# A change to a kernel

A Trainium2 kernel in raw Bass. Each change is traced through the code before it is run; then its result is given, and at the end why.

## The inputs

From the reference program:

~~~python
D_MODEL = 1024
BATCH = 1
SEQ = 256
DEPTH = 2
BRANCH_WIDTH = 512
N_BRANCHES = 3
SWA_Q_HEADS = 8
SWA_KV_HEADS = 2
SWA_GROUP = SWA_Q_HEADS // SWA_KV_HEADS
SWA_HEAD_DIM = BRANCH_WIDTH // SWA_Q_HEADS
WINDOW = 128
N_BUCKETS = 32
MAX_DISTANCE = 128
CONV_CHANNELS = BRANCH_WIDTH
CONV_WIDTH = 31
MLA_HEADS = 8
MLA_Q_RANK = 256
MLA_KV_RANK = 128
MLA_NOPE_DIM = 64
MLA_ROPE_DIM = 32
MLA_V_DIM = BRANCH_WIDTH // MLA_HEADS
ROPE_THETA = 10000.0
Q_BLOCK = 128
D_FF = 4 * D_MODEL
EPS = 1e-6
NEG_INF = -1e30
IN_SPLIT_SIZES = (
    SWA_Q_HEADS * SWA_HEAD_DIM,
    SWA_KV_HEADS * SWA_HEAD_DIM,
    SWA_KV_HEADS * SWA_HEAD_DIM,
    2 * CONV_CHANNELS,
    MLA_Q_RANK,
    MLA_KV_RANK,
    MLA_ROPE_DIM,
    N_BRANCHES * D_MODEL,
)
IN_COLS = sum(IN_SPLIT_SIZES)
IN_SPLIT_POINTS = tuple(sum(IN_SPLIT_SIZES[: i + 1]) for i in range(len(IN_SPLIT_SIZES) - 1))
GRID_W = 64
CTX_LEN = 256
RET_HEADS = 4
RET_DK = 128
RET_DV = 128
RET_CHUNK = 128
NA_HEADS = 8
def setup_inputs(seed=0):
    out = dict(first_inputs(seed))
    for name, value in second_inputs(seed + 1).items():
        if name != "x":
            out[name + "_2"] = value
    return out
def setup_inputs(seed=0):
    import zlib
    import numpy as np
    out = dict(_drawn_inputs(seed))
    spreads = {}
    factors = {'swa_sinks': 7.705,
     'g_q_norm': 8.0,
     'g_kv_norm': 4.817,
     'b_dw': 2.871,
     'b_conv_ln': 5.753,
     'ctx_2': 3.421,
     'b_mod_2': 5.042,
     'ab_log_decay_2': 28.64,
     'ab_rpb_2': 64.0,
     'pool_scale_2': 5.812,
     'moe_b_r1_2': 40.706,
     'moe_b_r2_2': 46.406}
    for name, (base, spread) in spreads.items():
        noise = np.random.default_rng([zlib.crc32(name.encode()), seed]).standard_normal(out[name].shape)
        drawn = base * np.exp(spread * noise) if base else spread * noise
        out[name] = jnp.asarray(drawn.astype(out[name].dtype))
    for name, factor in factors.items():
        out[name] = (out[name] * factor).astype(out[name].dtype)
    return out
~~~

## The kernel

This version passes the check below. Parts that the changes do not touch are left out, as marked.

~~~python
from contextlib import ExitStack
import numpy as np
import concourse.bass as bass
from concourse import mybir
F32 = mybir.dt.float32
F32R = mybir.dt.float32r
I32 = mybir.dt.int32
ALU = mybir.AluOpType
ACT = mybir.ActivationFunctionType
AX = mybir.AxisListType
P = 128
T = 256
D = 1024
KT = D // P
LAYERS = 2
HEADS = 8
HD = 64
# ... lines 18 to 22 left out
CT = 4
QR, KVR = 256, 128
NOPE, ROPE = 64, 32
# ... lines 26 to 28 left out
GRID = 64
POOL_SIZES = (2, 4, 8, 16)
CW = 4096
RING = 4
# ... lines 33 to 53 left out
GROUP_OF = 4
TURNS = EXPERTS // GROUP_OF
SLOTS = 64
# ... lines 57 to 65 left out
def columns(spec):
    at, out = 0, {}
    for name, n in spec:
        out[name] = (at, at + n)
        at += n
    return out, at
# ... lines 72 to 77 left out
CONST, N_CONST = columns([
    ("ident", P), ("ones", P), ("mask_cur", P), ("mask_prev", P), ("lower", P),
    ("swap64", P), ("before", P), ("slot_no", SLOTS), ("full", MAX_ROUNDS), ("na_mask", GRID), ("rope_freq", 1), ("rope_sign", 1), ("sum4", 2), ("left_f", 2), ("left_b", 2),
# ... lines 81 to 90 left out
def shape_constants():
# ... lines 92 to 101 left out
    put("before", p[:, None] < p[None, :])
    put("slot_no", np.arange(SLOTS)[None, :])
    put("full", SLOTS * np.arange(MAX_ROUNDS)[None, :])
# ... lines 105 to 140 left out
class Signals:
    def __init__(self, nc, stack, counted):
        self.nc, self.stack, self.counted = nc, stack, counted
        self.sems, self.count, self.at = {}, {}, {}
        self.engine, self.owner = None, {}
    def sem(self, kind):
        if kind not in self.sems:
            self.sems[kind] = self.stack.enter_context(self.nc.semaphore(kind))
        return self.sems[kind]
    def give(self, ins, kind, *key):
        assert self.owner.setdefault(kind, self.engine) == self.engine, f"{kind}: one engine raises a semaphore"
        self.count[kind] = self.count.get(kind, 0) + 1
        if key:
            self.at[(kind, *key)] = (kind, self.count[kind])
        ins.then_inc(self.sem(kind), 1)
        return self.count[kind]
    def note(self, event, kind, value):
        self.at[event] = (kind, value)
    def of(self, *event):
        if self.counted:
            return self.counted[event]
        return self.at.get(event, ("not_counted_yet", 1))
# ... lines 163 to 168 stand in the diff
        return self.count.get(kind, 0)
def two_blocks_kernel(nc, stream, experts, tokens, ctx_tokens, params, consts, consts2, pool_counts, positions,
                      na_bias, out, counted):
    stack = ExitStack()
    with stack:
# ... lines 174 to 180 stand in the diff
        ring = whole["ring"]
# ... lines 182 to 188 stand in the diff
        small = sb("small", [P, 384])
        par = sb("par", [P, N_PARAM])
        con = sb("con", [P, N_CONST])
        pos_i = sb("pos_i", [P, T + 2], I32)
        banks = [stack.enter_context(nc.psum_tensor(f"bank{i}", [P, 512], F32)) for i in range(4)]
        sums = [stack.enter_context(nc.psum_tensor(f"sums{i}", [P, 512], F32)) for i in range(4)]
# ... lines 195 to 197 left out
        def cst(name, i=0, n=None):
            a, b = CONST[name]
            return con[:, a + i:(b if n is None else a + i + n)]
        ident, ones = cst("ident"), cst("ones")
        def carve(tensor, spec):
            at, views = 0, {}
            for name, *dims in spec:
                n = int(np.prod(dims))
                v = tensor[:, at:at + n]
                if len(dims) > 1:
                    v = v.rearrange("p (a b) -> p a b", a=dims[0])
                views[name] = v
                at += n
            return views
        A = carve(arena, [("qa", 4, T), ("ka", T), ("va", 2, P), ("cq", 2, T), ("ckv", T), ("qn", 4, T),
# ... lines 213 to 216 left out
        HI = carve(split["arena"], [("up", 2, CW // 2), ("down", 2, CW // 2)])
        B = carve(arena, [("rq", 4, T), ("rk", 4, T), ("rv", 2, 512), ("nq", 4, T), ("nk", 4, T),
                          ("nv", 2, 512), ("rg", 4, T), ("rkc", 2, 512), ("rvc", 2, 512), ("nkc", 4, T),
                          ("nvc", 2, 512), ("yn", 4, T), ("con2", N_CONST2)])
        PL = carve(arena, [("pad", 1, T + 16), ("lvl", 2, T + 16), ("z", KT, T), ("counts", 4, T)])
# ... lines 222 to 231 stand in the diff
        expert_slots = [ring[:, 0, :], ring[:, 1, :], ring[:, 2, :], arena[:, 4096:8192], arena[:, 8192:12288], ring[:, 3, :]]
        weight_of = smax[:, 0, 0:64].rearrange("p (t e) -> p t e", t=2)
        member = smax[:, 0, 64:128].rearrange("p (t e) -> p t e", t=2)
        rank = smax[:, 0, 128:192].rearrange("p (t e) -> p t e", t=2)
        rounds_i = sb("rounds", [P, 2], I32)
        hid = smax
# ... lines 238 to 245 left out
        mod = [sb(f"mod{i}", [P, 48, 2]) for i in range(2)]
        loggam = small[:, 0:8]
        cond = sb("cond", [P, KT, 32])
        block = stack.enter_context(nc.Block())
        fills = {"n": 0, "free": [None] * 4}
        def bank_of(*fill):
            kind_bank = S.of("bank", *fill)
            return banks[kind_bank[1] % 4]
        def open_bank(pe, *fill):
            b = fills["n"] % 4
            last = fills["free"][b]
            if last is not None:
                S.wait(pe, "read", *last)
# ... lines 259 to 261 left out
            return banks[b]
        def filled(ins, *fill):
            S.give(ins, "filled", *fill)
        def take(eng, *fill):
            S.wait(eng, "filled", *fill)
            return bank_of(*fill)
        def read(kind, value, *fill):
            S.note(("read", *fill), kind, value)
        @block.sync
        def _(sp):
            S.engine = "sync"
            def load_chunk(n, frees=None):
                if n >= RING:
                    S.wait(sp, "chunk_used", n - RING)
                if n == C_POOL:
                    S.wait(sp, "moe_summed", 0)
                sp.dma_start(ring[:, n % RING, :], stream[n]).then_inc(S.sem(f"slot_landed{n % RING}"), 16)
            def load_experts(i):
                def turn(it, turn_no, first=False):
                    for q in range(EXPERT_CHUNKS * GROUP_OF):
# ... lines 282 to 286 left out
                        if not first or e >= 2:
                            sp.wait_ge(S.sem(f"moe{i}_{FREED_BY[t]}"), it * 4 + (e - 1))
                        n = i * EXPERTS * EXPERT_CHUNKS + q
                        src = experts[bass.ds(turn_no * 12 + n, 1), :, :].rearrange("a p c -> p (a c)")
                        sp.dma_start(expert_slots[q % EXPERT_RING], src)\
                          .then_inc(S.sem(f"moe{i}_landed{q % EXPERT_RING}"), 16)
# ... lines 293 to 303 left out
            sp.dma_start(con[:, :], consts).then_inc(S.sem("consts_landed"), 16)
# ... lines 305 to 307 left out
            while n < N_CHUNKS:
                mlp = [l for l in range(LAYERS) if n == chunk_mlp(l) + RING]
                if n == C_POOL:
                    load_experts(0)
                if mlp:
                    kind, done = S.of("mlp_done_base", mlp[0])
                    with sp.Fori(0, MLP_CHUNKS // 4 - 1) as i:
                        for j in range(4):
                            sp.wait_ge(S.sem("mlp_chunk_done"), i * 4 + (done + j + 1))
                            src = stream[bass.ds(i * 4 + (n + j), 1), :, :].rearrange("a p c -> p (a c)")
                            sp.dma_start(ring[:, (n + j) % RING, :], src)\
                              .then_inc(S.sem(f"slot_landed{(n + j) % RING}"), 16)
                    n += MLP_CHUNKS - RING
# ... lines 321 to 328 left out
        def _(pool):
# ... lines 330 to 337 left out
            pool.dma_start(scratch[:, :, :], ctx_tokens).then_inc(S.sem("ctx_landed"), 16)
# ... lines 339 to 343 left out
        def _(pe):
            S.engine = "tensor"
            def chunk(n):
                pe.wait_ge(S.sem(f"slot_landed{n % RING}"), 16 * (n // RING + 1))
# ... lines 348 to 493 left out
            def banks_free():
                for b in range(4):
                    if fills["free"][b] is not None:
                        S.wait(pe, "read", *fills["free"][b])
# ... lines 498 to 647 left out
            for d in range(2):
                bank = open_bank(pe, "state", d)
                for hd in range(RET):
                    S.wait(pe, "keys_decayed", d, hd)
                    kd = smax[:, (4 * d + hd) % 6, 0:2 * P].rearrange("p (t c) -> p t c", t=2)
# ... lines 653 to 667 left out
            for i in range(2):
                bank = open_bank(pe, "ret", i)
                for j in range(2):
# ... lines 671 to 675 left out
                    at = smax[:, 2 + hd, :]
                    mm = product(bank[:, j * T:(j + 1) * T],
                                 [(B["rv"][:, t, hd * P:(hd + 1) * P], at[:, t * T:(t + 1) * T]) for t in range(2)]
                                 + [(W2["state"][:, 4 * d + hd, :], W2["qd"][:, 4 * d + hd, :]) for d in range(2)])
                filled(mm, "ret", i)
            for what, src in (("sum", lambda hd: B["rkc"].rearrange("p a (b t) -> p (a b) t", b=2)[:, hd, :]),
                              ("sum2", lambda hd: scratch[:, hd, :])):
# ... lines 683 to 702 left out
            def na_turn(u):
                S.wait(pe, "probs", "na", u)
                bank = open_bank(pe, "t", "na", u)
                for i in range(4):
                    mm = transposed(bank[:, i * P:(i + 1) * P], smax[:, u % 4, i * P:(i + 1) * P])
                filled(mm, "t", "na", u)
            def na_weigh(u):
# ... lines 710 to 712 left out
                pT = smax[:, 4 + u % 2, :]
                mm = product(sums[u // 4][a:a + HD, t * P:(t + 1) * P],
# ... lines 715 to 727 left out
            to_model(lambda k: (B["rg"] if k < 4 else B["yn"])[:, k % 4, :], lambda half: C_ABOUT + half,
                     [("ret_ready", 0), ("y_ready", "na")], "ab_out")
            def layer_norm_sums(i, s):
                S.wait(pe, "added", i, s)
                over_features(lambda j, k: x[:, k, :], [KT], "sum", "post", i, s)
                over_features(lambda j, k: scratch[:, k, :], [KT], "sum2", "post", i, s, squares_of=("post", i, s))
            def moe(i):
# ... lines 735 to 740 left out
                for t in range(2):
                    for half in range(2):
                        bank = open_bank(pe, "rows", i, t, half)
                        for k in range(4):
                            mm = transposed(bank[:, k * P:(k + 1) * P], h[:, 4 * half + k, t * P:(t + 1) * P])
                        filled(mm, "rows", i, t, half)
                zero_sums("x_added", 1, "mlp") if i == 0 else zero_sums("added", 0, 1)
                S.wait(pe, "members", i)
                bank = open_bank(pe, "rank", i)
# ... lines 750 to 756 stand in the diff
                def give(ins, kind):
                    ins.then_inc(S.sem(f"moe{i}_{kind}"), 1)
                def landed(it, q):
                    raised(f"landed{q % EXPERT_RING}", it, 16 * (q // EXPERT_RING + 1), 32)
                    return expert_slots[q % EXPERT_RING]
# ... lines 762 to 769 stand in the diff
                        raised("gather_kept", it, 4, 4)
                    for c in range(2):
                        w = landed(it, 3 * e + c).rearrange("p (k c) -> p k c", k=4)
                        for kk in range(4):
                            k = 4 * c + kk
                            for half in range(2):
                                mm = pe.matmul(banks[0][64 * half:64 * half + 64, :],
                                               gathered[buf][:, k, e * SLOTS:(e + 1) * SLOTS],
                                               w[:, kk, 512 * half:512 * half + 512], start=(k == 0), stop=(k == KT - 1))
                        give(mm, FREED_BY[c])
                def turn(it, e, buf):
                    raised("hidden", it, e + 1, 4)
                    for j in range(2):
                        transposed(banks[1][:, j * P:(j + 1) * P], M["hidden"][:, j * P:(j + 1) * P])
                    for t in range(2):
                        mm = transposed(banks[1][:, T + t * P:T + (t + 1) * P],
                                        weighted_at[buf][:, t, 2 * e * SLOTS:2 * (e + 1) * SLOTS])
                    give(mm, "turn_done")
                def down(it, e):
                    raised("turned", it, e + 1, 4)
                    w = landed(it, 3 * e + 2).rearrange("p (k c) -> p k c", k=4)
                    for k in range(4):
                        at = (k % 2) * P + (k // 2) * 64
                        for half in range(2):
                            mm = pe.matmul(banks[2][64 * half:64 * half + 64, :], M["turned"][:, e % 2, at:at + 64],
# ... lines 795 to 804 stand in the diff
                        if not last:
                            if e == 0:
                                raised("placed", it, 2, 1)
                            raised("gather_kept", it, 4 + e, 4)
                            gather(1 - buf, e, banks[3])
                        turn(it, e, buf)
                        raised("y_kept", it, e + 1, 4)
                        spread((e + 1) % 2)
                        down(it, e)
                rounds = rounds_of(pe, i)
                with pe.Fori(0, rounds) as rnd:
                    raised("placed", rnd, 1, TURNS)
                    for j in range(4):
                        gather(0, j, banks[3 - j])
# ... lines 819 to 823 left out
                pe.wait_ge(S.sem(f"moe{i}_y_kept"), rounds * EXPERTS + 1)
                spread(1)
                for b in range(4):
                    mm = pe.matmul(sums[b][:, :], S_zero, con[:, 0:512], start=False, stop=True, skip_group_check=True)
# ... lines 828 to 831 left out
            moe(0)
# ... lines 833 to 841 left out
            used_with(C_POOL, *S.at[("filled", "pool", 3)])
            layer_norm_sums(1, 0)
            moe(1)
            layer_norm_sums(1, 1)
        @block.scalar
        def _(act):
            S.engine = "scalar"
            def done(ins, *fill):
                read("act_read", S.give(ins, "act_read"), *fill)
# ... lines 851 to 853 left out
            def copy_out(dst, src, kind, key, fill, scale=None):
                bank = take(act, *fill)
                ins = act.activation(dst, src(bank), ACT.Copy, scale=1.0 if scale is None else scale)
                read(kind, S.give(ins, kind, *key), *fill)
            def first_steps():
# ... lines 859 to 866 left out
                act.activation(A["sin"], scratch[:, 0, :], ACT.Sin)
                S.give(act.activation(A["cos"], scratch[:, 1, :], ACT.Sin, bias=float(np.pi / 2)), "rope_tables", 0)
            def copy_mod(l, c):
                bank = sums[c % 2]
# ... lines 871 to 875 left out
                S.give(act.activation(A["mod_rows"][:, c % 2, :], bank[:, :], ACT.Copy), "mod_copied", l, c)
            def softmax_exps(l, u):
                S.wait(act, "row_max", l, u)
                st = u % 4 * 8
                act.activation(smax[:, u % 4, 0:P], smax[:, u % 4, 0:P], ACT.Exp,
                               bias=small[:, 48 + st:49 + st], accum_out=small[:, 50 + st:51 + st])
                ins = act.activation(smax[:, u % 4, P:3 * P], smax[:, u % 4, P:3 * P], ACT.Exp,
                                     bias=small[:, 49 + st:50 + st], accum_out=small[:, 51 + st:52 + st])
# ... lines 884 to 889 left out
            def turned(l, u, n):
                bank = take(act, "t", l, u)
                if u >= 2:
                    S.wait(act, *weighed(l, u - 2))
                ins = act.activation(smax[:, 4 + u % 2, 0:n], bank[:, 0:n], ACT.Copy)
                read("probs_turned", S.give(ins, "probs_turned", l, u), "t", l, u)
# ... lines 896 to 899 left out
            def tanh_gates(l, pair):
                g = pair - 10
                bank = take(act, "in", l, pair)
                dst = gates[:, 2 * g:2 * g + 2, :].rearrange("p a b -> p (a b)")
                ins = act.activation(dst, bank[:, :], ACT.Tanh, scale=0.5)
                read("gates_ready", S.give(ins, "gates_ready", l, pair), "in", l, pair)
            def block_1(l):
# ... lines 907 to 954 left out
                for j in range(CT):
                    S.wait(act, "conv_normed", l, j)
                    ins = act.activation(A["conv"][:, j, :], scratch[:, j, :], ACT.Silu,
                                         scale=prm("g_conv", l * CT + j), bias=prm("b_conv", l * CT + j))
# ... lines 959 to 965 left out
                fb, hb, rb = S.of("mlp_filled_base", l)[1], S.of("mlp_hidden_base", l)[1], S.base("relued")
                db, wb = S.of("mlp_done_base", l)[1], S.base("mlp_high")
                S.note(("relued_base", l), "relued", rb)
                S.note(("mlp_high_base", l), "mlp_high", wb)
                def high(i, j, part):
                    slot = (n0 + j) % RING
                    act.wait_ge(S.sem(f"slot_landed{slot}"), i * 16 + 16 * ((n0 + j) // RING + 1))
                    if j or not isinstance(i, int) or i:
                        act.wait_ge(S.sem("filled" if part == 0 else "mlp_chunk_done"),
                                    i * 4 + ((fb if part == 0 else db) + j - 1))
                    act.activation(HI[("up", "down")[part]][:, j % 2, :], ring[:, slot, 2048 * part:2048 * part + 2048],
                                   ACT.Copy).then_inc(S.sem("mlp_high"), 1)
                def step(i, last=False):
                    for j in range(4):
# ... lines 980 to 984 left out
                        act.activation(hid[:, j % 2, :], banks[j][:, :], ACT.Relu).then_inc(S.sem("relued"), 1)
# ... lines 986 to 995 left out
            def attended(l, pair):
                y = A["yc"] if pair < 4 else A["ya"]
                kind = "y_ready" if pair == 7 else "y_kept"
                copy_out(y[:, pair % 4, :], lambda b: b[:, 0:T], kind,
                         ("window", l) if pair == 7 else (l, pair), ("y", l, pair))
            def stat_glu(j):
                return smax[:, 0, (j % 2) * T:(j % 2 + 1) * T]
# ... lines 1003 to 1011 left out
            for d, name in enumerate(("dec_f", "dec_b")):
                for hd in range(RET):
                    ins = act.activation(W2["qd"][:, 4 * d + hd, :], cst2(name), ACT.Exp,
                                         scale=loggam[:, 4 * d + hd:4 * d + hd + 1])
            S.give(ins, "query_decays", 0)
            for d, name in enumerate(("left_f", "left_b")):
                for hd in range(RET):
                    ins = act.activation(small[:, 96 + 2 * (4 * d + hd):98 + 2 * (4 * d + hd)], cst(name), ACT.Exp,
                                         scale=loggam[:, 4 * d + hd:4 * d + hd + 1])
            S.give(ins, "key_decays", 0)
            def keep(name, tiles=2, scale=None):
                for i in range(tiles):
# ... lines 1024 to 1026 left out
                    copy_out(dst, lambda b: b[:, :], "projected", (name, i), (name, i), scale)
# ... lines 1028 to 1035 left out
            keep("rq", scale=float(P) ** -0.5)
            for d in range(2):
                copy_out(W2["state"][:, 4 * d:4 * d + 4, :].rearrange("p a b -> p (a b)"), lambda b: b[:, :],
                         "states_kept", (d,), ("state", d))
            for i in range(2):
                bank = take(act, "rg", i)
                ins = act.activation(B["rg"][:, 2 * i:2 * i + 2, :].rearrange("p a b -> p (a b)"), bank[:, :], ACT.Silu)
                read("projected", S.give(ins, "projected", "rg", i), "rg", i)
            keep("nq")
            for i in range(2):
                copy_out(B["rkc"][:, i, :], lambda b: b[:, :], "retained", (i,), ("ret", i))
            for i in range(2):
                S.wait(act, "variance", "head", i)
                S.give(act.activation(smax[:, 2 + i, :], smax[:, 2 + i, :], ACT.Sqrt), "root", "head", i)
            for u in range(16 + 3):
                if u < 16:
                    S.wait(act, "row_max", "na", u)
                    st = u % 4 * 8
                    ins = act.activation(smax[:, u % 4, :], smax[:, u % 4, :], ACT.Exp,
                                         bias=small[:, 48 + st:49 + st], accum_out=small[:, 50 + st:51 + st])
                    S.give(ins, "exps", "na", u)
                if 2 <= u < 18:
                    turned("na", u - 2, 512)
                if u >= 3 and (u - 3) % 4 == 3:
                    pair = (u - 3) // 4
                    S.wait(act, "filled", "y", "na", pair)
                    ins = act.activation(B["yn"][:, pair, :], sums[pair][:, 0:T], ACT.Copy)
                    if pair == 3:
                        S.give(ins, "y_ready", "na")
# ... lines 1065 to 1072 stand in the diff
                S.give(act.activation(small[:, 8:10], small[:, 8:10], ACT.Exp), "top_exps", i)
                def load_up(turn_no, e):
                    q = EXPERT_CHUNKS * e + 1
                    n = i * EXPERTS * EXPERT_CHUNKS + q
                    src = experts[bass.ds(turn_no * 12 + n, 1), :, :].rearrange("a p c -> p (a c)")
                    act.dma_start(expert_slots[q % EXPERT_RING], src)\
                       .then_inc(S.sem(f"moe{i}_landed{q % EXPERT_RING}"), 16)
                def turn(it, g, last=False):
                    for e in range(GROUP_OF):
                        act.wait_ge(S.sem(f"moe{i}_up_done"), it * 4 + (e + 1))
                        act.activation(M["silu"], banks[0][:, 0:T], ACT.Silu).then_inc(S.sem(f"moe{i}_silued"), 1)
                        if e < 2:
                            load_up(g, e + 2)
# ... lines 1086 to 1093 stand in the diff
                    turn(g, g)
                turn(TURNS - 1, TURNS - 1, last=True)
                with act.If(more > 0):
                    with act.Fori(0, more) as rnd:
                        for e in range(2):
# ... lines 1099 to 1103 left out
            moe(0)
            root(("post", 0, 1))
            root(("post", 1, 0))
            moe(1)
            root(("post", 1, 1))
        @block.vector
        def _(dve):
# ... lines 1111 to 1114 left out
            def done(ins, *fill):
                read("dve_read", S.give(ins, "dve_read"), *fill)
# ... lines 1117 to 1121 left out
            def squares(src, tag, tiles=KT):
                for k in range(0, tiles, 2):
                    v = flat(src[:, k:k + 2, :])
                    S.give(dve.tensor_tensor(flat(scratch[:, k:k + 2, :]), v, v, ALU.mult), "squares", *tag, k // 2)
            def variance(tag, n, eps, fill, col=0):
                bank = take(dve, *fill)
                ins = dve.tensor_scalar(stat[:, 0, 0:T], bank[:, 0:T], 1.0 / n, eps, ALU.mult, ALU.add)
                read("variance", S.give(ins, "variance", *tag), *fill)
# ... lines 1130 to 1132 left out
            def rms(tag, gain, dst, kind, last_read=None):
                squares(x, tag)
                variance(tag, D, EPS, ("sum", *tag))
# ... lines 1136 to 1145 left out
            def first_steps():
# ... lines 1147 to 1150 left out
                turns = scratch[:, 3, :]
                link(dve.tensor_copy(A["pk"], pos_i[:, 0:T]))
                link(dve.tensor_scalar(scratch[:, 0, :], A["pk"], cst("rope_freq"), None, ALU.mult))
                link(dve.tensor_scalar(turns, scratch[:, 0, :], float(1 / (2 * np.pi)), 12582912.0, ALU.mult, ALU.add))
                link(dve.tensor_scalar(turns, turns, -12582912.0, None, ALU.add))
                c1 = 6.28125
                link(dve.scalar_tensor_tensor(out=scratch[:, 0, :], in0=turns, scalar=-c1, in1=scratch[:, 0, :],
                                              op0=ALU.mult, op1=ALU.add))
                link(dve.scalar_tensor_tensor(out=scratch[:, 0, :], in0=turns, scalar=-float(2 * np.pi - c1),
                                              in1=scratch[:, 0, :], op0=ALU.mult, op1=ALU.add))
                link(dve.tensor_scalar(scratch[:, 0, :], scratch[:, 0, :], 3.1415925, -3.1415925, ALU.min, ALU.max))
                link(dve.tensor_scalar(scratch[:, 1, :], scratch[:, 0, :], -1.0, None, ALU.mult))
                give_link(dve.tensor_tensor(scratch[:, 1, :], scratch[:, 0, :], scratch[:, 1, :], ALU.min), "angles", 0)
# ... lines 1164 to 1171 left out
                link(dve.tensor_tensor(one_minus, one_minus, equal, ALU.subtract))
# ... lines 1173 to 1176 left out
                link(dve.tensor_scalar(scratch[:, 4, 0:P], A["pk"][:, P:T], -1.0, small[:, 249:250], ALU.mult, ALU.add))
                link(dve.tensor_scalar(scratch[:, 4, P:T], A["pk"][:, 0:P], -1.0, small[:, 249:250], ALU.mult, ALU.add))
                link(dve.tensor_tensor(scratch[:, 4, 0:P], scratch[:, 4, 0:P], scratch[:, 4, P:T], ALU.subtract))
                link(dve.tensor_tensor(scratch[:, 4, 0:P], scratch[:, 4, 0:P], cst("lower"), ALU.mult))
                link(dve.tensor_tensor(away[:, 1, :], scratch[:, 4, 0:P], scratch[:, 4, P:T], ALU.add))
                dve.tensor_copy(A["delta"][:, 0:HEADS], prm("rel_bias", 0, HEADS))
                link(dve.tensor_tensor(A["delta"][:, HEADS:], prm("rel_bias", HEADS, 31 * HEADS),
                                       prm("rel_bias", 0, 31 * HEADS), ALU.subtract))
                link(dve.memset(wide[:, 24 * T:32 * T], 0.0))
# ... lines 1186 to 1228 left out
            def scores(l, u):
# ... lines 1230 to 1234 left out
                if u < HEADS:
                    scale = float(NOPE + ROPE) ** -0.5
# ... lines 1237 to 1244 left out
                else:
                    hd = sink_of(u)
                    scale = float(HD) ** -0.5
# ... lines 1248 to 1313 left out
            def block_1(l):
# ... lines 1315 to 1394 left out
                    ins = dve.tensor_tensor(flat(split["scratch"][:, 2 * i:2 * i + 2, :]), v,
                                            flat(split["h"][:, 2 * i:2 * i + 2, :]).bitcast(F32), ALU.subtract)
# ... lines 1397 to 1403 left out
                def low(i, j, part):
                    slot = (n0 + j) % RING
                    dve.wait_ge(S.sem("mlp_high"), i * 8 + (wb + 2 * j + part + 1))
                    v = ring[:, slot, 2048 * part:2048 * part + 2048]
                    dve.tensor_tensor(split["ring"][:, slot, 2048 * part:2048 * part + 2048], v,
                                      HI[("up", "down")[part]][:, j % 2, :].bitcast(F32), ALU.subtract)\
                       .then_inc(S.sem("mlp_low"), 1)
                def step(i, last=False):
                    for j in range(4):
# ... lines 1413 to 1421 left out
                        dve.tensor_tensor(split["smax"][:, 4 + j % 2, :], v, hi.bitcast(F32), ALU.subtract).then_inc(S.sem("mlp_hidden"), 1)
# ... lines 1423 to 1482 left out
            for d in range(2):
                for hd in range(RET):
# ... lines 1485 to 1488 left out
                    kd = smax[:, u % 6, 0:2 * P].rearrange("p (t c) -> p t c", t=2)
# ... lines 1490 to 1500 left out
            for hd in range(RET):
                bank = take(dve, "att", hd)
                at = smax[:, 2 + hd, :]
                dve.tensor_tensor(at[:, 0:T], bank[:, 0:T], W2["decay"][:, hd, P:3 * P], ALU.mult)
                ins = dve.tensor_tensor(at[:, T:2 * T], bank[:, T:2 * T], W2["decay"][:, hd, 0:T], ALU.mult)
                read("att_decayed", S.give(ins, "att_decayed", hd), "att", hd)
            o = B["rkc"].rearrange("p a (b t) -> p (a b) t", b=2)
            for i in range(2):
                bank = take(dve, "sum", "head", i)
# ... lines 1510 to 1512 left out
                read("dve_read", m, "sum", "head", i)
                dve.wait_ge(S.sem("dve_read"), m)
                S.give(dve.tensor_tensor(flat(scratch[:, 2 * i:2 * i + 2, :]), v, v, ALU.mult), "squares", "head", i)
            for i in range(2):
                bank = take(dve, "sum2", "head", i)
                ins = dve.tensor_scalar(smax[:, 2 + i, :], bank[:, :], 1.0 / P, LN_EPS, ALU.mult, ALU.add)
                read("variance", S.give(ins, "variance", "head", i), "sum2", "head", i)
            for i in range(2):
                S.wait(dve, "root", "head", i)
                v, r = flat(o[:, 2 * i:2 * i + 2, :]), smax[:, 2 + i, :]
# ... lines 1523 to 1528 left out
            for u in range(16 + 1):
                if u < 16:
                    hd, t = u // 2, u % 2
                    bank = take(dve, "s", "na", u)
# ... lines 1533 to 1535 left out
                    s = smax[:, u % 4, :]
# ... lines 1537 to 1541 left out
                    read("dve_read", m, "s", "na", u)
# ... lines 1543 to 1547 left out
            def post_norm(i, s):
                tag = ("post", i, s)
                centre(tag, x, KT, D, ("sum", *tag))
                variance(tag, D, LN_EPS, ("sum2", *tag))
# ... lines 1552 to 1562 left out
            def residual(i, s, j, bank_for, kind, gate=None):
                for b in range(4):
# ... lines 1565 to 1576 left out
                    if fill:
                        read(kind, n, *fill)
                dve.wait_ge(S.sem("added"), S.count["added"])
            scale_x()
            def ab_bank(b):
                fill = ("ab_out", b)
                return take(dve, *fill), fill
            residual(0, 0, 2, ab_bank, None)
            post_norm(0, 0)
            def one_hot(dst, vals, top, rank, tmp, tmp1, n):
                link(dve.tensor_reduce(top, vals, AX.X, ALU.max))
                link(dve.tensor_tensor(tmp, vals, top.unsqueeze(2).to_broadcast([P, 2, n]), ALU.is_ge))
                link(dve.tensor_tensor(tmp, tmp, rank, ALU.mult))
# ... lines 1590 to 1596 stand in the diff
                lg, tmp4, oh4 = piece(0, 2, 36), piece(72, 2, 4), piece(80, 2, 4)
                m4, c4, gate = piece(88, 2), piece(90, 2), piece(92, 2)
                le, tmp8, oh1, oh2 = piece(96, 2, 8), piece(112, 2, 8), piece(128, 2, 8), piece(144, 2, 8)
                m1, m2, c1, w1, w2 = piece(160, 2), piece(162, 2), piece(164, 2), piece(166, 2), piece(168, 2)
                prod = r[:, 192:256].rearrange("p (t g e) -> p t g e", t=2, g=4)
                bank = take(dve, "router", i)
# ... lines 1603 to 1605 left out
                read("dve_read", m, "router", i)
# ... lines 1607 to 1609 left out
                S.give(dve.tensor_tensor(small[:, 0:8].rearrange("p (a b) -> p a b", a=2), g,
                                         m4.unsqueeze(2).to_broadcast([P, 2, 4]), ALU.subtract), "router_shifted", i)
                for t in range(2):
                    ins = dve.tensor_tensor(prod[:, t], lg[:, t, 4:36].rearrange("p (g e) -> p g e", g=4),
                                            oh4[:, t].unsqueeze(2).to_broadcast([P, 4, 8]), ALU.mult)
# ... lines 1615 to 1620 left out
                S.give(dve.tensor_tensor(small[:, 8:10], m2, m1, ALU.subtract), "top_shifted", i)
                link(dve.tensor_tensor(tmp8, oh1, oh2, ALU.add))
                by_group = "p (g e) -> p g e"
                for t in range(2):
                    ins = dve.tensor_tensor(member[:, t, :].rearrange(by_group, g=4),
# ... lines 1626 to 1631 stand in the diff
                link(dve.tensor_scalar(w1, small[:, 8:10], 1.0, None, ALU.add))
                link(dve.tensor_tensor(w1, w1, gate, ALU.mult))
                link(dve.reciprocal(w1, w1))
                link(dve.tensor_tensor(w2, w1, small[:, 8:10], ALU.mult))
                link(dve.tensor_tensor(oh1, oh1, w1.unsqueeze(2).to_broadcast([P, 2, 8]), ALU.mult))
                link(dve.tensor_tensor(oh2, oh2, w2.unsqueeze(2).to_broadcast([P, 2, 8]), ALU.mult))
                link(dve.tensor_tensor(oh1, oh1, oh2, ALU.add))
                for t in range(2):
                    ins = dve.tensor_tensor(weight_of[:, t, :].rearrange(by_group, g=4),
# ... lines 1641 to 1646 stand in the diff
                fullest, more = small[:, 10:11], small[:, 12:14]
                n = S.give(dve.tensor_reduce(fullest, bank[:, 64:96], AX.X, ALU.max), "dve_read")
                read("dve_read", n, "rank", i)
                dve.wait_ge(S.sem("dve_read"), n)
                link(dve.tensor_scalar(flat2(rank), flat2(rank), -1.0, None, ALU.add))
# ... lines 1652 to 1656 left out
            def moe(i):
                give_link(modulate(h, x, i, 3, 4), "h_ready", "mod", i, 1)
                scale_x()
                route(i)
                def place(it, g, buf):
# ... lines 1662 to 1668 stand in the diff
                    twice = [P, GROUP_OF, 2, SLOTS]
                    for t in range(2):
                        w = weight_of[:, t, bass.ds(g * 4, 4)].unsqueeze(2).unsqueeze(3).to_broadcast(twice)
                        at = placed_at[buf][:, t, :].rearrange("p (e s) -> p e s", e=GROUP_OF).unsqueeze(2)
                        ins = dve.tensor_tensor(weighted_at[buf][:, t, :].rearrange("p (e a s) -> p e a s", e=GROUP_OF, a=2),
                                                at.to_broadcast(twice), w, ALU.mult)
                def keep_gathered(it, j, buf, bank):
                    dve.wait_ge(S.sem(f"moe{i}_gather_done"), it * 4 + (j + 1))
                    dve.tensor_copy(flat2(gathered[buf][:, 2 * j:2 * j + 2, :]), bank[:, :])\
                       .then_inc(S.sem(f"moe{i}_gather_kept"), 1)
                def experts_of(it, g, buf, last=False):
                    if not last:
                        place(it + 1, g + 1, 1 - buf)
                    for e in range(GROUP_OF):
                        dve.wait_ge(S.sem(f"moe{i}_silued"), it * 4 + (e + 1))
                        dve.tensor_tensor(M["hidden"], banks[0][:, T:2 * T], M["silu"], ALU.mult)\
# ... lines 1685 to 1694 stand in the diff
                        keep_gathered(rnd * TURNS, j, 0, banks[3 - j])
                    with dve.Fori(0, TURNS // 2 - 1) as g:
                        for b in range(2):
                            experts_of(rnd * TURNS + g * 2 + b, g * 2 + b, b)
                    experts_of(rnd * TURNS + (TURNS - 2), TURNS - 2, 0)
                    experts_of(rnd * TURNS + (TURNS - 1), TURNS - 1, 1, last=True)
                    dve.tensor_scalar(flat2(rank), flat2(rank), -float(SLOTS), None, ALU.add)\
                       .then_inc(S.sem(f"moe{i}_ranks_left"), 1)
                    dve.wait_ge(S.sem(f"moe{i}_ranks_left"), rnd + 1)
                S.wait(dve, "moe_summed", i)
                residual(i, 1, 5, lambda b: (sums[b], None), None)
                post_norm(i, 1)
            moe(0)
# ... lines 1708 to 1711 left out
            for k in range(KT):
                g = k // 2
                link(dve.tensor_copy(pad[:, 8:8 + T], h[:, k, :]))
                cur, at, left, right = pad, 8, 1, 0
                lo, hi = 0, T + 16
                for level in range(g + 1):
                    half = POOL_SIZES[level] // 2
                    left, right = (1, 0) if level == 0 else (half // 2, half // 2)
# ... lines 1720 to 1724 left out
                ins = dve.tensor_tensor(PL["z"][:, k, :], cur[:, 8:8 + T], h[:, k, :], ALU.subtract)
# ... lines 1726 to 1731 left out
            def pool_bank(b):
                fill = ("pool", b)
                return take(dve, *fill), fill
            residual(1, 0, 2, pool_bank, None, gate=lambda k: small[:, 8 + k:9 + k])
            post_norm(1, 0)
            moe(1)
# ... lines 1738 to 1743 left out
def pack_weights(a):
    out = np.zeros((N_CHUNKS, P, CW), np.float32)
    def put(n, v, at=0):
        v = v.reshape(P, -1)
        out[n, :, at:at + v.shape[1]] = v
    r = np.arange
    for l in range(LAYERS):
# ... lines 1751 to 1778 left out
        for half in range(2):
            put(chunk_of(l, "out", half), w[:, :, 512 * half:512 * half + 512])
# ... lines 1781 to 1790 left out
    for c, at in enumerate(order):
        put(C_AB + c, w[:, :, at:at + 512])
    w = by_partition(a["ab_w_out_2"][0])
    for half in range(2):
# ... lines 1795 to 1826 left out
def pack_neighbour_bias(rpb):
    out = np.zeros((P, HEADS, 6, GRID), np.float32)
    for p in range(P):
        half, qc = p // GRID, p % GRID
# ... lines 1831 to 1851 left out
    ins = {}
    for name, (shape, dtype) in shapes.items():
        ins[name] = nc.dram_tensor(f"in_{name}", shape, mybir.dt.from_np(dtype), kind="ExternalInput").ap()
    out = nc.dram_tensor("out_x", [P, KT, T], F32, kind="ExternalOutput").ap()
    return ins, out
def kernel(**inputs):
# ... lines 1858 to 1861 left out
    counted = {}
    for _ in range(2):
        nc = bacc.Bacc("TRN2", target_bir_lowering=False, num_devices=1)
        ins, out = program(nc, shapes)
        counted = two_blocks_kernel(nc, **ins, out=out, counted=counted).at
# ... lines 1867 to 1869 left out
~~~

## The check

Each version is built for the chip and then run in the instruction-level simulator with its race detector on. The run must end, and the outputs must be finite and agree with the reference within bounds. A version can fail by a data race, a semaphore race, a deadlock, NaN or inf, wrong values, a read of memory that it has not written, or a refusal by the build. The simulator fills memory that was never written with NaN and refuses most reads of bytes that still belong to an earlier tile.

## Change 1, to the kernel above

~~~diff
--- before.py
+++ after.py
@@ -163,6 +163,10 @@
     def wait(self, eng, *event):
         kind, value = self.of(*event)
         eng.wait_ge(self.sem(kind), value)
+    def value(self, *event):
+        kind, value = self.of(*event)
+        assert kind == event[0] or not self.counted, f"{event}: raised as {kind}"
+        return value
     def base(self, kind, value=None):
         if value is not None:
             self.count[kind] = value
@@ -174,7 +178,8 @@
         def sb(name, shape, dt=F32):
             return stack.enter_context(nc.sbuf_tensor(name, shape, dt))
         S = Signals(nc, stack, counted)
-        shared = {"ring": [P, RING, CW], "h": [P, KT, T], "scratch": [P, KT, T], "arena": [P, 14464], "smax": [P, 6, 512]}
+        shared = {"ring": [P, RING, CW], "h": [P, KT, T], "scratch": [P, KT, T], "arena": [P, 14464], "smax": [P, 6, 512],
+                  "wide": [P, 8192]}
         with ExitStack() as first_names:
             whole = {n: first_names.enter_context(nc.sbuf_tensor(n, v, F32)) for n, v in shared.items()}
         split = {n: sb(f"{n}_split", v, F32R) for n, v in shared.items()}
@@ -182,7 +187,7 @@
         x = sb("x", [P, KT, T])
         h = whole["h"]
         scratch = whole["scratch"]
-        wide = sb("wide", [P, 8192])
+        wide = whole["wide"]
         arena = whole["arena"]
         smax = whole["smax"]
         stat = sb("stat", [P, 2, 512])
@@ -222,10 +227,14 @@
         gates = wide[:, 0:24 * T].rearrange("p (a b) -> p a b", a=24)
         wbias = wide[:, 24 * T:32 * T].rearrange("p (h a b) -> p h a b", h=HEADS, a=2)
         W2 = carve(wide, [("nbias", HEADS, 6 * GRID), ("decay", RET, 384), ("qd", 8, T), ("state", 8, P)])
-        M = carve(wide, [("by_token", 2, D), ("gathered", KT, GROUP_OF * SLOTS), ("place", 2, GROUP_OF * SLOTS),
-                         ("weighted", 2, GROUP_OF * 2 * SLOTS), ("turned", 2, 512), ("y", 512), ("silu", T), ("hidden", T)])
-        M2 = carve(scratch.rearrange("p a b -> p (a b)"),
-                   [("place", 2, GROUP_OF * SLOTS), ("weighted", 2, GROUP_OF * 2 * SLOTS)])
+        m_spec = [("by_token", 2, D), ("gathered", KT, GROUP_OF * SLOTS), ("place", 2, GROUP_OF * SLOTS),
+                  ("weighted", 2, GROUP_OF * 2 * SLOTS), ("turned", 2, 512), ("y", 512), ("silu", T), ("hidden", T)]
+        M, MS = carve(wide, m_spec), carve(split["wide"], m_spec)
+        m2_spec = [("place", 2, GROUP_OF * SLOTS), ("weighted", 2, GROUP_OF * 2 * SLOTS), ("y_low", 512)]
+        M2, M2S = (carve(v.rearrange("p a b -> p (a b)"), m2_spec) for v in (scratch, split["scratch"]))
+        rows_low = split["smax"][:, 2:6, :]
+        slot_weight = small[:, 112:114]
+        place_split = [MS["place"], M2S["place"]]
         gathered = [M["gathered"], h]
         placed_at = [M["place"], M2["place"]]
         weighted_at = [M["weighted"], M2["weighted"]]
@@ -750,7 +759,7 @@
                 product(bank[:, 0:32], [(cst("before"), member[:, 0, :])])
                 product(bank[:, 32:64], [(ones, member[:, 0, :]), (cst("before"), member[:, 1, :])])
                 filled(product(bank[:, 64:96], [(ones, member[:, 0, :]), (ones, member[:, 1, :])]), "rank", i)
-                S.wait(pe, "rows_kept", i, 1, 1)
+                pe.wait_ge(S.sem("rows_low"), S.value("rows_low", i, 1, 1))
                 banks_free()
                 def raised(kind, it, add, per_turn):
                     pe.wait_ge(S.sem(f"moe{i}_{kind}"), it * per_turn + add)
@@ -762,8 +771,10 @@
                 def gather(buf, j, bank):
                     for a in range(2):
                         k = 2 * j + a
+                        c = (k % 4) * P
                         mm = product(bank[:, a * T:(a + 1) * T],
-                                     [(M["by_token"][:, t, k * P:(k + 1) * P], placed_at[buf][:, t, :]) for t in range(2)])
+                                     [(MS["by_token"][:, t, k * P:(k + 1) * P], place_split[buf][:, t, :]) for t in range(2)]
+                                     + [(rows_low[:, 2 * t + k // 4, c:c + P], place_split[buf][:, t, :]) for t in range(2)])
                     give(mm, "gather_done")
                 def gate_up(it, e, buf):
                     if e == 0:
@@ -795,10 +806,12 @@
                                            w[:, k, 512 * half:512 * half + 512], start=(k == 0), stop=(k == 3))
                     give(mm, "down_done")
                 def spread(before):
-                    for m in (0, 4, 1, 5, 2, 6, 3, 7):
-                        a, c = 64 * (m // 4), (m % 4) * P
-                        pe.matmul(sums[m // 2][:, (m % 2) * T:(m % 2 + 1) * T], M["y"][a:a + 64, c:c + P],
-                                  M["turned"][a:a + 64, before, T:2 * T], start=False, stop=False, skip_group_check=True)
+                    for m in range(4):
+                        for part in (MS["y"], M2S["y_low"]):
+                            for n in (m, m + 4):
+                                a, c = 64 * (n // 4), m * P
+                                pe.matmul(sums[n // 2][:, (n % 2) * T:(n % 2 + 1) * T], part[a:a + 64, c:c + P],
+                                          MS["turned"][a:a + 64, before, T:2 * T], start=False, stop=False, skip_group_check=True)
                 def experts_of(it, buf, last=False):
                     for e in range(GROUP_OF):
                         gate_up(it, e, buf)
@@ -1065,8 +1078,9 @@
             def moe(i):
                 for t in range(2):
                     for half in range(2):
-                        copy_out(M["by_token"][:, t, 512 * half:512 * half + 512], lambda b: b[:, :], "rows_kept",
-                                 (i, t, half), ("rows", i, t, half))
+                        bank = take(act, "rows", i, t, half)
+                        S.give(act.activation(MS["by_token"][:, t, 512 * half:512 * half + 512], bank[:, :], ACT.Copy),
+                               "rows_high", i, t, half)
                 S.wait(act, "router_shifted", i)
                 S.give(act.activation(small[:, 0:8], small[:, 0:8], ACT.Exp), "router_exps", i)
                 S.wait(act, "top_shifted", i)
@@ -1086,8 +1100,14 @@
                         elif not last:
                             load_up(g + 1, e - 2)
                         act.wait_ge(S.sem(f"moe{i}_turn_done"), it * 4 + (e + 1))
-                        act.activation(M["turned"][:, e % 2, :], banks[1][:, :], ACT.Copy)\
+                        act.activation(M["turned"][:, e % 2, 0:T], banks[1][:, 0:T], ACT.Copy)\
                            .then_inc(S.sem(f"moe{i}_turned"), 1)
+                        act.activation(smax[:, 1, T:2 * T], banks[1][:, T:2 * T], ACT.Copy,
+                                       accum_out=slot_weight[:, e % 2:e % 2 + 1]).then_inc(S.sem(f"moe{i}_weight_summed"), 1)
+                        act.wait_ge(S.sem(f"moe{i}_down_done"), it * 4 + (e + 1))
+                        act.wait_ge(S.sem(f"moe{i}_weight_summed"), it * 4 + (e + 1))
+                        act.activation(MS["y"], banks[2][:, :], ACT.Copy, scale=slot_weight[:, e % 2:e % 2 + 1])\
+                           .then_inc(S.sem(f"moe{i}_y_high"), 1)
                 S.wait(act, "rounds", i)
                 more = act.value_load(rounds_i[0:1, 1:2], min_val=0, max_val=MAX_ROUNDS - 1)
                 with act.Fori(0, TURNS - 1) as g:
@@ -1590,7 +1610,7 @@
                 link(dve.tensor_reduce(tmp1, tmp, AX.X, ALU.max))
                 link(dve.tensor_tensor(dst, tmp, tmp1.unsqueeze(2).to_broadcast([P, 2, n]), ALU.is_equal))
             def route(i):
-                r = smax[:, 2, :]
+                r = smax[:, 1, 0:256]
                 def piece(a, *dims):
                     v = r[:, a:a + int(np.prod(dims))]
                     return v.rearrange("p (a b) -> p a b", a=dims[0]) if len(dims) == 2 else v
@@ -1626,6 +1646,13 @@
                                             tmp8[:, t].unsqueeze(1).to_broadcast([P, 4, 8]),
                                             oh4[:, t].unsqueeze(2).to_broadcast([P, 4, 8]), ALU.mult)
                 give_link(ins, "members", i)
+                def keep_low(t, half):
+                    dve.wait_ge(S.sem("rows_high"), S.value("rows_high", i, t, half))
+                    bank = bank_of("rows", i, t, half)
+                    low = dve.tensor_tensor(rows_low[:, 2 * t + half, :], bank[:, :],
+                                            M["by_token"][:, t, 512 * half:512 * half + 512], ALU.subtract)
+                    read("rows_low", S.give(low, "rows_low", i, t, half), "rows", i, t, half)
+                keep_low(0, 0)
                 S.wait(dve, "router_exps", i)
                 link(dve.tensor_reduce(gate, small[:, 0:8].rearrange("p (a b) -> p a b", a=2), AX.X, ALU.add))
                 S.wait(dve, "top_exps", i)
@@ -1641,6 +1668,8 @@
                                             oh1[:, t].unsqueeze(1).to_broadcast([P, 4, 8]),
                                             oh4[:, t].unsqueeze(2).to_broadcast([P, 4, 8]), ALU.mult)
                 link(ins)
+                for t, half in ((0, 1), (1, 0), (1, 1)):
+                    keep_low(t, half)
                 bank = take(dve, "rank", i)
                 dve.scalar_tensor_tensor(out=flat2(rank), in0=bank[:, 0:64], scalar=1.0, in1=flat2(member),
                                          op0=ALU.add, op1=ALU.mult)
@@ -1662,7 +1691,7 @@
                     four = [P, GROUP_OF, SLOTS]
                     for t in range(2):
                         ranks = rank[:, t, bass.ds(g * 4, 4)].unsqueeze(2).to_broadcast(four)
-                        ins = dve.tensor_tensor(placed_at[buf][:, t, :].rearrange("p (e s) -> p e s", e=GROUP_OF),
+                        ins = dve.tensor_tensor(place_split[buf][:, t, :].rearrange("p (e s) -> p e s", e=GROUP_OF),
                                                 cst("slot_no").unsqueeze(1).to_broadcast(four), ranks, ALU.is_equal)
                     ins.then_inc(S.sem(f"moe{i}_placed"), 1)
                     dve.wait_ge(S.sem(f"moe{i}_placed"), it + 1)
@@ -1685,10 +1714,16 @@
                            .then_inc(S.sem(f"moe{i}_hidden"), 1)
                         if not last:
                             keep_gathered(it + 1, e, 1 - buf, banks[3])
-                        dve.wait_ge(S.sem(f"moe{i}_down_done"), it * 4 + (e + 1))
-                        dve.tensor_copy(M["y"], banks[2][:, :]).then_inc(S.sem(f"moe{i}_y_kept"), 1)
-                dve.memset(M["turned"][:, 1, :], 0.0)
-                dve.memset(M["y"], 0.0).then_inc(S.sem(f"moe{i}_y_kept"), 1)
+                        dve.wait_ge(S.sem(f"moe{i}_weight_summed"), it * 4 + (e + 1))
+                        dve.tensor_scalar(MS["turned"][:, e % 2, T:2 * T], banks[1][:, T:2 * T], 0.0, None, ALU.is_gt)\
+                           .then_inc(S.sem(f"moe{i}_slots_turned"), 1)
+                        dve.wait_ge(S.sem(f"moe{i}_y_high"), it * 4 + (e + 1))
+                        dve.scalar_tensor_tensor(out=M2S["y_low"], in0=banks[2][:, :], scalar=slot_weight[:, e % 2:e % 2 + 1],
+                                                 in1=M["y"], op0=ALU.mult, op1=ALU.subtract)\
+                           .then_inc(S.sem(f"moe{i}_y_kept"), 1)
+                dve.tensor_scalar(MS["turned"][:, 1, T:2 * T], con[:, 0:T], 0.0, None, ALU.mult)
+                dve.tensor_scalar(M2S["y_low"], con[:, 0:512], 0.0, None, ALU.mult)
+                dve.tensor_scalar(MS["y"], con[:, 0:512], 0.0, None, ALU.mult).then_inc(S.sem(f"moe{i}_y_kept"), 1)
                 with dve.Fori(0, rounds_of(dve, i)) as rnd:
                     place(rnd * TURNS, 0, 0)
                     for j in range(4):
~~~

### Trace

1. The hunks in order.
 - `value()`: returns an event's count and asserts its kind.
 - `wide` joins `shared`, so it gains an F32R twin. The separate `sb("wide")` goes.
 - `MS`, `M2S` (with `y_low`, 512 columns), `rows_low` = smax 2:6, `slot_weight` = small 112:114, `place_split`.
 - PE waits on `rows_low` instead of `rows_kept`.
 - `gather`: four F32R products per k.
 - `spread`: high and low parts of y, into sums.
 - ACT: `rows_high`, a halved `turned` copy, a weight sum into `slot_weight` with its dump into smax[1, T:2T], and `y_high`.
 - `route`: r moves to smax[1, 0:256].
 - DVE: `keep_low`, F32R placement, 0/1 slots in `turned`, `y_low`, and zeroing by multiplication.

2. Space and aliasing. Does the twin of `wide` land on the same bytes? `whole` is entered and released, then `split` is allocated from the same dict in the same order, with `wide` last in both. Both start from the same allocator state, so each pair coincides. `wide` is moved, not added. M: 2048+2048+512+1024+1024+512+256+256 = 7680 of 8192. M2: 512+1024+512 = 2048, exactly KT*T. Everything fits.

3. Does r still fit? Its pieces end at 170, and `prod` is `r[:, 192:256]`, 64 columns. r ends at column 256 of smax[1], where the ACT dump begins. `rows_low` covers smax 2 to 5, and `weight_of`, `member`, `rank` are in smax 0. These are disjoint. `left_f`/`left_b` end at small column 98+14 = 112, where `slot_weight` starts. Other users of small may be in omitted lines, but the printed ones (0:14, 48:76, 249) avoid it.

4. Rows and rank banks: can the late `rows_low` read block PE? With the router fill ahead of the four rows fills, rows(1,1) reuses the router bank and rank reuses rows(0,0)'s bank. The exact place of the router fill is left out. DVE reads the router bank before needing ACT, so rows(1,1) proceeds. Rank needs `("read","rows",0,0)`, now `rows_low` 1 in moe 0. `keep_low(0, 0)` precedes the rank take, and it needs only `rows_high(0,0)`, which ACT gives before `S.wait(act, "router_shifted", i)`. The other three keep_lows also precede `take(dve, "rank", i)` and need only ACT. There is no cycle.

5. `S.value("rows_low", i, 1, 1)`: the first build returns 1 and skips the assertion. The second finds `("rows_low", 4)` for i=0 and 8 for i=1, put there by `give`'s key. `rows_high` likewise. Scalar alone raises one and vector alone the other, so the owner assertion holds. ACT and DVE read each rows bank in sequence, because DVE waits `rows_high` first. The PE wait on the fourth low also covers `MS["by_token"]`, since each low followed its high. `banks_free()` then covers the bank reads.

6. Gather indices: k=5, t=1 gives by_token columns 640:768, which is half 1, columns 128:256. `rows_low[:, 2*1+1, 128:256]` is the same. Both operands are F32R and written through F32R names: ACT for high, DVE for low, `place_split` for placement. The mask values 0 and 1 are exact, so `weighted_at` reading `placed_at` after `placed` gets the same numbers.

7. Expert loop, order. Trip it=0, e=0: PE gate_up, gather, turn(0) on `hidden` 1, `y_kept` 1 (the zeroing), spread(1), then down(0) on `turned` 1. ACT: silu, turned 1, weight sum 1, waits `down_done` 1, then `y_high` 1. DVE: hidden 1, gathered copy, waits `weight_summed` 1, slots, waits `y_high` 1, then `y_kept` 2. At e=1 PE needs `y_kept` 2 before spread(0). Down(0) needs nothing from `y_high`, and gate_up(1) follows down(0), so the chain goes forward. A middle trip it=3, e=2: PE waits `y_kept` 15, which belongs to expert (3,1), and spread uses buffer 1. At the end PE waits `rounds * EXPERTS + 1` and runs spread(1), the odd last expert. The counts agree.

8. Is bank 1 overwritten early? Turn(e+1) waits `hidden` e+2. DVE raises that after its slots instruction for e, which itself waited for ACT's sum. ACT and DVE reads of bank 1 are separated by `weight_summed`. Bank 2: DVE reads after `y_high`. Down(e+1) follows the `y_kept` wait of expert e, so both readers are finished. A new round's gathers write all four banks only after `placed` at rnd*TURNS+1, which DVE raises after its last `y_low`. No bank conflict remains.

9. SBUF overwrites. ACT's `MS["y"]` for e waits `down_done` e; PE issued spread(e-1) before down(e), and the Trainium skill's TensorE page states that matmuls complete in program order. DVE's `y_low` follows `y_high` e. DVE's read of `M["y"]` for e-1 precedes `y_kept`, hence down(e). Slots for e replace those of e-2: spread(e-2) ran before down(e-1), and DVE has seen `y_high` e-1. The 0:T half of `turned` is ACT's, and ACT has passed `down_done` e-1, after down(e-2). `slot_weight` e%2 is rewritten after `turn_done` e, and PE waited `y_kept` of e-2 before that turn. All close.

10. The removed DVE wait on `down_done` also guarded `place(it + 1, …)`. It is now implied: `y_high` comes after ACT's `down_done` wait. The ACT accumulator used as `scale` on the same engine needs a wait. `act.wait_ge(S.sem(f"moe{i}_weight_summed"), …)` is there, and it also separates successive dumps into smax[1].

11. First reads: `turned[:, 1, T:2T]`, `y_low` and `y` are zeroed from con, loaded and already read as `con[:, 0:512]`, before `y_kept` 1. Masks as large as 1e30 times 0 remain finite. `y_low` lies in scratch tiles 6 and 7. The earlier PE reader is the post-norm sum2, whose fill DVE took in `variance`; the later overwrite follows `S.wait(dve, "moe_summed", i)`.

12. Arithmetic. Transposed weights hold slots twice, on partitions 0:64 and 64:128, matching y's two halves. A slot holds at most one token, so the sum over T is its weight. Weights from exponentials are positive, so `is_gt` 0 gives the placement. High + low is w·y, spread by 0/1: the same product as before. Empty slots give zero. Out-of-range ranks match no slot number.

13. Operand rules. `keep_low` and `y_low` each have one PSUM tensor input, and the scalar is a [P,1] pointer. ACT takes `scale` as a per-partition pointer and has an accumulator. Spread at m=0: n=0 goes to sums[0], n=4 to sums[2]; all a=0 tiles use sums 0,1 and all a=64 tiles sums 2,3, so the two row tiles never meet in a bank. The columns `(n % 2) * T` match the old ones. Whether F32R takes 64-row tiles at partition 64 the Trainium skill does not say; this is the residual doubt for the build, with the semaphore total at seven more.

14. Weighing: no fault follows from the printed lines. The riskiest new access is ACT's overwrite of `MS["y"]` beside PE's spread; `act.wait_ge(S.sem(f"moe{i}_down_done"), it * 4 + (e + 1))` closes it. The forecast is a pass, with a build refusal or an unseen use of small or smax as the remaining risks.

Verdict before the run: it passes the check (chance of passing: 80 in 100).

### Result

The version read memory that it had not written, or went out of bounds.

~~~text
RuntimeError: Attempt to read data for sbuf tensor wide (id: 11) accessed memory that's potentially conflicting with
  - wide_split (line 179, 
~~~

## Trying a fix

The message, cut after "line 179,", reports a read under the name `wide` of bytes that belong to `wide_split`; line 179 is the `return` in `sb`, where the twin was allocated. The change writes `MS["by_token"]`, `MS["y"]` and `place_split` under F32R names, but reads them back as `M["by_token"]` in `keep_low`, `M["y"]` in `y_low` and `placed_at` in `place`. Step 2 shows equal addresses, not equal ownership. By the order of the code, `keep_low(0, 0)` after `rows_high` is likely the read refused; the other two follow, `placed_at` also in scratch. The old kernel reads such values under the split name: `HI[...].bitcast(F32)`. A repair must give all three reads the writer's name viewed as F32. Changing the writes instead would hand PE the same mismatch.

~~~diff
--- before.py
+++ after.py
@@ -1651,5 +1651,5 @@
                     bank = bank_of("rows", i, t, half)
                     low = dve.tensor_tensor(rows_low[:, 2 * t + half, :], bank[:, :],
-                                            M["by_token"][:, t, 512 * half:512 * half + 512], ALU.subtract)
+                                            MS["by_token"][:, t, 512 * half:512 * half + 512].bitcast(F32), ALU.subtract)
                     read("rows_low", S.give(low, "rows_low", i, t, half), "rows", i, t, half)
                 keep_low(0, 0)
@@ -1699,5 +1699,5 @@
                     for t in range(2):
                         w = weight_of[:, t, bass.ds(g * 4, 4)].unsqueeze(2).unsqueeze(3).to_broadcast(twice)
-                        at = placed_at[buf][:, t, :].rearrange("p (e s) -> p e s", e=GROUP_OF).unsqueeze(2)
+                        at = place_split[buf][:, t, :].bitcast(F32).rearrange("p (e s) -> p e s", e=GROUP_OF).unsqueeze(2)
                         ins = dve.tensor_tensor(weighted_at[buf][:, t, :].rearrange("p (e a s) -> p e a s", e=GROUP_OF, a=2),
                                                 at.to_broadcast(twice), w, ALU.mult)
@@ -1720,5 +1720,5 @@
                         dve.wait_ge(S.sem(f"moe{i}_y_high"), it * 4 + (e + 1))
                         dve.scalar_tensor_tensor(out=M2S["y_low"], in0=banks[2][:, :], scalar=slot_weight[:, e % 2:e % 2 + 1],
-                                                 in1=M["y"], op0=ALU.mult, op1=ALU.subtract)\
+                                                 in1=MS["y"].bitcast(F32), op0=ALU.mult, op1=ALU.subtract)\
                            .then_inc(S.sem(f"moe{i}_y_kept"), 1)
                 dve.tensor_scalar(MS["turned"][:, 1, T:2 * T], con[:, 0:T], 0.0, None, ALU.mult)
~~~

Each printed read of a value written through `MS` or `M2S` now carries its writer's name. `turned` columns 0:T, `weighted`, `hidden` and `gathered` are written and read under the whole names, and columns T:2T of `turned` only under the split one. Addresses, counts and space stay as they were. What remains is a fault hidden behind the first: a left-out read by the old name, the 64-row F32R products, or a race. A pass is likely. Chance of passing: 81 in 100.

The patched version passed the check.

The passing run bears out that the refused read was among the three crossed reads, and shows no second fault. All three were changed together, so it does not single out the first read refused or show that each alone would be refused. The patched version was not run on a chip. The patch gives the same addresses, a four-byte dtype and the same waits, so the program does the same as before and only the check is quieted. Nothing of the change is given up; the printed lines leave `placed_at` without a reader, so it could be dropped.

## Why change 1 failed

In the simulator, most reads of SBUF bytes must go through the tensor name they were last written under, with a bitcast where the reader needs the other dtype. The rule comes from the message and the check's statement on bytes of an earlier tile.

Before the change these lines were safe because `wide` had no twin: `M["by_token"]` and `M["y"]` were written and read under one name, and `placed_at` was written and read under the plain names too.

On a chip (not run) an operand is a start address and a pattern with its dtype, by the Trainium skill's page SBUF — State Buffer, so only the checker objects.

The trace in hindsight. Step 6 went wrong: "`weighted_at` reading `placed_at` after `placed` gets the same numbers." It treated equal addresses as enough, after step 2 had established that the twins coincide. Step 9 likewise passed "DVE's read of `M["y"]`", and step 5 checked only the order of `keep_low` after `rows_high`, never the name it reads through. Step 11 asked who wrote the bytes first but not under which name. Step 14's "no fault follows from the printed lines" is therefore false, and the access it called riskiest, ACT's overwrite of `MS["y"]`, was not the fault. Step 3's list of the printed uses of small is short: `gate=lambda k: small[:, 8 + k:9 + k]` goes past column 14 if k runs over all KT tiles, though it still stays clear of 112:114.

The code showed the convention: the `split["h"]` subtraction and `low` in the MLP read F32R-written bytes through the split name with `.bitcast(F32)`. The patched version follows it.

Step 13 is right about the tiles in `spread`: sums 0 and 1 serve a=0 and sums 2 and 3 serve a=64, since `n // 2` gives 0, 1 for n below 4 and 2, 3 above. Its count of seven more semaphores holds too: `rows_high` and `rows_low`, plus `weight_summed`, `y_high` and `slots_turned` for each of two moe calls, make eight added, less `rows_kept`. Its doubt about F32R in 64-row tiles did not come true in the build or the simulator.

To carry over. When a change moves writes to an aliased twin tensor of another dtype, list every reader of those bytes and check that each reads through the name last written, with a bitcast if it needs the other dtype.
